# A change to a kernel

A Trainium2 kernel in raw Bass. Each change is traced through the code before it is run; then its result is given, and at the end why.

## The inputs

From the reference program:

~~~python
D_MODEL = 1024
BATCH = 1
SEQ = 512
DEPTH = 1
DEC_BATCH = 8
DEC_SEQ = 8
PAST_LEN = 2048
PAGE_SIZE = 128
A_GROUPS = ((128, 1), (512, 4), (2048, 16))
A_N_GROUPS = 3
A_HEADS = 8
A_HEAD_DIM = 64
A_WIDTH = A_HEADS * A_HEAD_DIM
A_STEPS = 128
A_BLOCK = 128
B_CHUNK = 128
B_GROUPS = 8
B_WIDTH = D_MODEL
B_GROUP_DIM = B_WIDTH // B_GROUPS
MOE_GROUPS = 4
MOE_EXPERTS_PER_GROUP = 4
MOE_EXPERTS = MOE_GROUPS * MOE_EXPERTS_PER_GROUP
MOE_TOP_K = 2
MOE_HIDDEN = 512
EPS = 1e-6
IN_COLS = 3 * A_N_GROUPS * A_WIDTH + 2 * B_WIDTH + 2 * D_MODEL
kernel_name = 'hybrid_dilated_attn_sgu_hmoe_step'
_drawn_inputs = setup_inputs
def setup_inputs(seed: int = 0) -> dict:
    key = jax.random.key(seed)
    ks = iter(jax.random.split(key, 40))
    def nrm(shape, scale):
        return jax.random.normal(next(ks), shape, jnp.float32) * scale
    L, D = DEPTH, D_MODEL
    x_prompt = nrm((BATCH, SEQ, D), 1.0)
    x_sample = nrm((DEC_BATCH, DEC_SEQ, D), 1.0)
    cache_kv_w128 = nrm((L, DEC_BATCH, min(A_GROUPS[0][0], PAST_LEN), 2, A_HEADS, A_HEAD_DIM), 1.0)
    cache_kv_w512 = nrm((L, DEC_BATCH, min(A_GROUPS[1][0], PAST_LEN), 2, A_HEADS, A_HEAD_DIM), 1.0)
    cache_kv_w2048 = nrm((L, DEC_BATCH, min(A_GROUPS[2][0], PAST_LEN), 2, A_HEADS, A_HEAD_DIM), 1.0)
    c_prompt = nrm((BATCH, D), 1.0)
    c_sample = nrm((DEC_BATCH, D), 1.0)
    return {
        'x_prompt': x_prompt,
        'x_sample': x_sample,
        'cache_kv_w128': cache_kv_w128,
        'cache_kv_w512': cache_kv_w512,
        'cache_kv_w2048': cache_kv_w2048,
        'c_prompt': c_prompt,
        'c_sample': c_sample,
        'w_ada': nrm((L, D, 6 * D), 0.5 * D ** -0.5),
        'b_ada': nrm((L, 6 * D), 0.02),
        'norm1_g': 1.0 + nrm((L, D), 0.05),
        'norm2_g': 1.0 + nrm((L, D), 0.05),
        'w_in': nrm((L, D, IN_COLS), D ** -0.5),
        'sgu_ln_g': 1.0 + nrm((L, B_WIDTH), 0.05),
        'sgu_ln_b': nrm((L, B_WIDTH), 0.02),
        'sgu_w': jnp.tril(nrm((L, B_GROUPS, B_CHUNK, B_CHUNK), B_CHUNK ** -0.5)),
        'sgu_b': 1.0 + nrm((L, B_GROUPS, B_CHUNK), 0.1),
        'w_pa': nrm((L, A_WIDTH, D), A_WIDTH ** -0.5),
        'w_pb': nrm((L, B_WIDTH, D), B_WIDTH ** -0.5),
        'w_o': nrm((L, D, D), D ** -0.5),
        'w_route_group': nrm((L, D, MOE_GROUPS), D ** -0.5),
        'b_route_group': nrm((L, MOE_GROUPS), 0.01),
        'w_route_expert': nrm((L, MOE_GROUPS, D, MOE_EXPERTS_PER_GROUP), D ** -0.5),
        'b_route_expert': nrm((L, MOE_GROUPS, MOE_EXPERTS_PER_GROUP), 0.01),
        'w_gate': nrm((L, MOE_EXPERTS, D, MOE_HIDDEN), D ** -0.5),
        'w_up': nrm((L, MOE_EXPERTS, D, MOE_HIDDEN), D ** -0.5),
        'w_down': nrm((L, MOE_EXPERTS, MOE_HIDDEN, D), MOE_HIDDEN ** -0.5),
        'normf_g': 1.0 + nrm((D,), 0.05),
        'w_ada_final': nrm((D, 2 * D), 0.5 * D ** -0.5),
        'b_ada_final': nrm((2 * D,), 0.02),
    }
def setup_inputs(seed=0):
    import zlib
    import numpy as np
    out = dict(_drawn_inputs(seed))
    spreads = {}
    factors = {'cache_kv_w128': 5.943,
     'cache_kv_w512': 2.905,
     'norm2_g': 3.394,
     'sgu_ln_b': 2.753,
     'sgu_b': 4.274,
     'b_route_group': 8.0,
     'b_route_expert': 8.0,
     'cache_kv_w2048': 4.329}
    for name, (base, spread) in spreads.items():
        noise = np.random.default_rng([zlib.crc32(name.encode()), seed]).standard_normal(out[name].shape)
        drawn = base * np.exp(spread * noise) if base else spread * noise
        out[name] = __import__('jax').numpy.asarray(drawn.astype(out[name].dtype))
    for name, factor in factors.items():
        out[name] = (out[name] * factor).astype(out[name].dtype)
    return out
~~~

## The kernel

This version passes the check below. Parts that the changes do not touch are left out, as marked.

~~~python
from contextlib import ExitStack
import numpy as np
import concourse.bass as bass
from concourse import mybir
F32 = mybir.dt.float32
F32R = mybir.dt.float32r
U32 = mybir.dt.uint32
ALU = mybir.AluOpType
ACT = mybir.ActivationFunctionType
AX = mybir.AxisListType
P = 128
D = 1024
KD = D // P
SEQ, NB, NT = 512, 8, 8
NS = NB * NT
TILES = 5
ROWS = [P] * 4 + [NS]
TOK = SEQ + NS
H, DH = 8, 64
AW = H * DH
# ... lines 21 to 23 left out
CH = 512
# ... lines 25 to 29 left out
SLOTS = 4
# ... lines 31 to 44 left out
    at = 0
# ... lines 46 to 115 left out
def copy_keys(tp, KT, kTs, wait_keys_read):
    def copy(eng, unit, b, x):
# ... lines 118 to 128 left out
        if tp.users[u] == "act":
            unit.activation(dst[:, :, 0:STEPS], src, ACT.Copy).then_inc(tp.done(u), 1)
# ... lines 131 to 133 left out
class Ring:
# ... lines 135 to 137 left out
        self.users, self.first = [], {}
    def stage(self, name, uses, user):
        self.first[name] = len(self.users)
        self.users += [user] * uses
    def bank(self, m):
        return self.banks[m % len(self.banks)]
    def wait_empty(self, pe, m):
        if m >= len(self.banks):
            self.wait_emptied(pe, m - len(self.banks))
    def wait_emptied(self, eng, m):
        user = self.users[m]
        eng.wait_ge(self.emptied[user], self.users[:m + 1].count(user))
    def wait_filled(self, eng, m):
        eng.wait_ge(self.filled, m + 1)
    def done(self, m):
        return self.emptied[self.users[m]]
def build(nc, t, out):
    ctx = ExitStack()
    with ctx:
        def sem(name):
            return ctx.enter_context(nc.semaphore(name))
# ... lines 159 to 161 left out
        HT0 = ring_w
        MIX0 = HT0 + 2 * KD * TOK
        WK0 = MIX0 + TILES * D
        KEPT0 = WK0 + WORK
        STAT0 = KEPT0 + 768 * 2 + 1536 + 2304
        base = -(-nc.sbuf_base // 32) * 32
# ... lines 168 to 171 left out
        def c_(name, rows=P):
            a, b = CST[name]
            return cst[0:rows, a:b]
        def shaped(v, shape):
            if len(shape) == 2:
                return v.rearrange("p (a b) -> p a b", a=shape[0])
            if len(shape) == 3:
                return v.rearrange("p (a b c) -> p a b c", a=shape[0], b=shape[1])
            if len(shape) == 4:
                return v.rearrange("p (a b c d) -> p a b c d", a=shape[0], b=shape[1], c=shape[2])
            return v
        def at(start, *shape):
            return shaped(arena[:, start:start + int(np.prod(shape))], shape)
        laid = {}
        def part(start, *shape):
            n = int(np.prod(shape))
            if (start, n) not in laid:
                laid[start, n] = nc.alloc_sbuf_tensor_at(f"part_{start}_{n}", [P, n], F32R, offset=base + 4 * start)
            return shaped(laid[start, n][:, :], shape)
        def parts(start, lo_start, *shape):
            return part(start, *shape), part(lo_start, *shape)
        def slot(n):
            return at((n % SLOTS) * SLOT, SLOT)
        def half_slot(n):
            first = (n % SLOTS) * SLOT
            return at(first, 4, CH), *parts(first + HALF, first, 4, CH)
        hT, hT_lo = parts(HT0, HT0 + KD * TOK, KD, TOK)
        h4_raw = at(HT0, KD, TOK)[:, :, SEQ:TOK]
        h4, h4_lo = parts(KEPT0, KEPT0 + KD * NS, KD, NS)
        mix = at(MIX0, TILES, D)
        qTs = kept[:, 0:768].rearrange("p (g j n) -> p g j n", g=3, j=4)
        kTs = kept[:, 768:1536].rearrange("p (g j n) -> p g j n", g=3, j=4)
# ... lines 204 to 210 stand in the diff
        ob4_raw = at(WK0, KD, TOK)[:, :, SEQ:TOK]
        sguw = at(WK0 + 12288, H, P)
        sguT = at(WK0 + 13312, H, P)
        sguTs = at(WK0 + 14336, H, NS)
        crow = at(MIX0, D)
        modrow = at(MIX0 + 1024, CH)
        modbias = at(MIX0 + 2048, CH)
        junk1 = at(MIX0 + 3072, D)
# ... lines 219 to 221 left out
        qT = at(MIX0 + 7168, 4, SEQ)
        kT = at(MIX0 + 9216, 4, SEQ)
# ... lines 224 to 285 left out
        ahead = [at(WK0 + 12288, 4, CH), at(TAIL0 + 2 * D, 4, CH)]
# ... lines 287 to 296 left out
        ss, rs, lnr = stat[:, 152:157], stat[:, 160:165], stat[:, 168:173]
# ... lines 298 to 302 left out
        const_in, x_in, c_in = sem("const_in"), sem("x_in"), sem("c_in")
        slot_in = [sem(f"slot_in{i}") for i in range(SLOTS)]
        mm_filled, mm_act, mm_dve = sem("mm_filled"), sem("mm_act"), sem("mm_dve")
        tp_filled, tp_act, tp_dve = sem("tp_filled"), sem("tp_act"), sem("tp_dve")
        act_step, dve_step, pool_step = sem("act_step"), sem("dve_step"), sem("pool_step")
        silu_done = sem("silu_done")
        hi_done, lo_done = sem("hi_done"), sem("lo_done")
        turned_hi = sem("turned_hi")
        row_out, mod_in = sem("row_out"), [sem(f"mod_in{n}") for n in range(2)]
        ada_read, ada_out = sem("ada_read"), sem("ada_out")
        samples_read = sem("samples_read")
        rowbias_in = [sem(f"rowbias_in{n}") for n in range(2)]
        q_zero, gain_used = sem("q_zero"), sem("gain_used")
        bias_zero, mix_out, mix_back = sem("bias_zero"), sem("mix_out"), sem("mix_back")
# ... lines 317 to 324 stand in the diff
        vnew_in = [sem(f"vnew_in{i}") for i in range(2)]
        q_spread, kt_read, s_max, s_exp, p_ready = (sem(n) for n in (
            "q_spread", "kt_read", "s_max", "s_exp", "p_ready"))
        def pair(name):
            return [sem(f"{name}{n}") for n in range(2)]
        half_in = [sem(f"half_in{n}") for n in range(MOE_SLOTS)]
        ahead_in = pair("ahead_in")
        idx_in, xg_in, dest_in, y_out = pair("idx_in"), pair("xg_in"), pair("dest_in"), pair("y_out")
        x_filled, x_hi, x_lo, gate_read, gate_filled, sg_done, up_read, up_filled, ac_done = (sem(n) for n in (
            "x_filled", "x_hi", "x_lo", "gate_read", "gate_filled", "sg_done", "up_read", "up_filled", "ac_done"))
        at_filled, at_hi, at_lo, y0_filled, y1_filled, y0_out, y1_out, e_hi, e_lo = (sem(n) for n in (
            "at_filled", "at_hi", "at_lo", "y0_filled", "y1_filled", "y0_out", "y1_out", "e_hi", "e_lo"))
        sq3, var3, sqrt3, y_done, y_final = (sem(n) for n in ("sq3", "var3", "sqrt3", "y_done", "y_final"))
        yg_in = [sem(f"yg_in{i}") for i in range(TILES)]
        x2_done, y_zero, y_zeroed, spread_done, y_gathered, y_gated = (sem(n) for n in (
            "x2_done", "y_zero", "y_zeroed", "spread_done", "y_gathered", "y_gated"))
        pool_turn = sem("pool_turn")
# ... lines 342 to 348 stand in the diff
        lgT_filled, lgT_out, before_done = sem("lgT_filled"), sem("lgT_out"), sem("before_done")
        hot_done, hot_filled, slot_ready = sem("hot_done"), sem("hot_filled"), sem("slot_ready")
        kv_out, abias_in, scored, exped, oin_in, lse_dif, lse_exp, oc_done = (
            sem(n) for n in ("kv_out", "abias_in", "scored", "exped",
                             "oin_in", "lse_dif", "lse_exp", "oc_done"))
# ... lines 354 to 364 stand in the diff
        mm.stage("u", 2 * TILES, "act")
        mm.stage("sgu", 2 * TILES, "dve")
        tp.stage("ob4", 2, "act")
        tp.stage("ob", 2 * (TILES - 1), "dve")
        mm.stage("gb", 2 * TILES, "act")
        mm.stage("pb", 2 * TILES, "dve")
        GT = [(g, i, [i - 1, i] if g == 0 and i else [i]) for g in range(3) for i in range(4)]
        for g in range(3):
            if g == 0:
                mm.stage("q0", TILES, "act")
            mm.stage(f"k{g}", TILES, "dve")
            mm.stage(f"w{g}", TILES, "act")
# ... lines 377 to 422 left out
        w_in, w_ada, w_adaf = t["w_in"][0], t["w_ada"][0], t["w_ada_final"]
        ADA_COLS = 4 * CH
        ada = [(w_ada, t["b_ada"][0], G) for G in range(3)] + [(w_adaf, t["b_ada_final"], 0)]
        QKV = 3 * 3 * AW
        stream, S0 = [], {}
# ... lines 428 to 434 left out
        def put_chunks(name, last, w, js, between=None):
            for j, pair_ in zip(js, last):
                for m, h in zip(pair_, halves(w, j)):
                    put(name, [m], h)
                    split[-1] = True
                    if between is not None:
                        put_ada(between, 1)
# ... lines 442 to 447 left out
        def projected(name, n=1):
            return [(bank_of(name, j, 0), mm.first[name] + TILES * j + TILES - 1) for j in range(n)]
        def tile_by_tile(name):
            last = projected(name, 2)
            return [(last[0][1],) * 2, last[1]]
        def quarters(m):
            return [(mm.bank(m)[64 * q:64 * q + NS, 256 * q:256 * q + 256], slice(256 * q, 256 * q + 256)) for q in range(2)]
        def put_ada(G, count):
            w, _, col = ada[G]
            for _ in range(count):
                k = len(S0.get(f"ada{G}", []))
# ... lines 459 to 465 stand in the diff
        for g in range(3):
            for j, x in enumerate("qkw"):
                put_chunks(f"{x}{g}", projected(f"{x}{g}"), w_in, [3 * j + g], between=g + 1)
            put_ada(g + 1, 2)
        caches = [t[f"cache_kv_w{w}"][0] for w in WINS]
        def keys_of(b, kv, g):
            c = caches[g][b].rearrange("(c r) kv h d -> c r kv (h d)", r=DILS[g])
            return c[:, 0:NC_CLS[g], kv, :]
        def kv_slots(b, kv, last):
            put(f"{'KV'[kv]}{b}", last, [(slice(0, 1), keys_of(b, kv, 0)), (slice(1, 5), keys_of(b, kv, 1))],
                [(slice(0, 8), keys_of(b, kv, 2))])
        for b in range(NB + 1):
# ... lines 478 to 487 left out
        slot_total, totals = [], [0] * SLOTS
# ... lines 489 to 510 left out
        def wait_slot_read(eng, n):
            last = slot_last[n]
            if isinstance(last, tuple):
                eng.wait_ge(ada_read if last[0] == "ada" else tp_filled, last[1] + 1)
            else:
                eng.wait_ge(mm_filled, last + 1)
# ... lines 517 to 523 left out
        def wait_keys_read(eng, n):
            b, x = divmod(n, XT)
            quad = [x < x1_ for _, x1_ in QUADS].index(True)
            if quad == 3:
                eng.wait_ge(mm_filled, mm.first[f"ss{b}"] + 1)
            else:
                eng.wait_ge(kt_read, 3 * b + quad + 1)
        def store_rows(eng, G):
            eng.wait_ge(ada_out, G + 1)
            for j in range(4):
                r, at_ = 4 * (G - 1) + j, 32 * j
                cols = slice((r % 6) * CH, (r % 6 + 1) * CH)
                eng.dma_start(modp[r // 6:r // 6 + 1, cols], row_a[at_:at_ + 1, :]).then_inc(row_out, 16)
                eng.dma_start(mods[r // 6].rearrange("(b t) n -> b t n", t=NT)[:, :, cols],
                              row_a[at_ + 1:at_ + 9, :].unsqueeze(1).to_broadcast([NB, NT, CH])).then_inc(row_out, 16)
        def load_modulation(eng, norm):
            eng.wait_ge(row_out, 32 * (8, 12)[norm])
            for v, which in enumerate((2, 0, 1)):
                cols = slice(v * D, (v + 1) * D)
                eng.dma_start(mod[:, which, 0, :], modp[norm:norm + 1, cols].partition_broadcast(P)).then_inc(mod_in[norm], 16)
# ... lines 544 to 549 stand in the diff
                if split[n]:
                    sp.dma_start(half_slot(n)[0], src).then_inc(slot_in[n % SLOTS], 16)
                else:
                    for part_, a in src if isinstance(src, list) else [(slice(0, src.shape[1]), src)]:
                        dst = slot(n).rearrange("p (k n) -> p k n", n=a.shape[-1])[:, part_, :]
                        sp.dma_start(dst, a).then_inc(slot_in[n % SLOTS], 16)
                for G in range(1, 4):
                    if n == S0[f"ada{G}"][-1] + SLOTS + 1:
                        store_rows(sp, G)
            def load(w, e, at_, h):
                src = w[bass.ds(e, 1)] if at_ < 4 else w[bass.ds(e, 1), :, h * CH:(h + 1) * CH]
                src = src.rearrange("a (k p) n -> p (a k) n", p=P)
                src = src[:, 4 * h:4 * h + 4, :] if at_ < 4 else src
                sp.dma_start(expert_half(at_ + h)[0], src).then_inc(half_in[at_ + h], 16)
            for at_ in range(3):
                last = max(n for n in range(N_SLOTS) if n % SLOTS == at_)
                wait_slot_read(sp, last)
                load(t[("w_gate", "w_up")[at_ // 2]][0], 0, at_ - at_ % 2, at_ % 2)
            sp.wait_ge(mm_filled, mm.first["wo"] + 2 * TILES)
            for h in range(2):
                load(t["w_down"][0], 0, 4, h)
            sp.wait_ge(mm_filled, mm.first["lgT"] + TILES - 1)
            load(t["w_up"][0], 0, 2, 1)
            def next_pair(w, at_, read, n, e):
                for h in range(2):
                    sp.wait_ge(read[h], n)
                    load(w, e, at_, h)
            gate1 = t["w_gate"][0][1].rearrange("(k p) n -> p k n", p=P)
            sp.dma_start(ahead[0], gate1[:, 0:4, :]).then_inc(ahead_in[0], 16)
            sp.wait_ge(h2_out, 16 * TILES)
            sp.dma_start(ahead[1], gate1[:, 4:8, :]).then_inc(ahead_in[1], 16)
            for par in range(2):
                sp.wait_ge(xg_in[par], 16)
# ... lines 583 to 595 left out
            for i in range(TILES):
                sp.wait_ge(y_done, i + 1)
                dst = out["y_prompt"][i * P:(i + 1) * P, :] if i < 4 else out["y_sample"]
                sp.dma_start(dst, x1[0:ROWS[i], i, :]).then_inc(y_final, 16)
            sp.wait_ge(y_final, 16 * TILES)
        @block.gpsimd
        def _(pool):
# ... lines 603 to 611 stand in the diff
                    c0 = col * ADA_COLS + j * CH
                    pool.dma_start(dst[32 * j:32 * j + 9, :], b[c0:c0 + CH].rearrange("(a n) -> a n", a=1
                                                                                     ).partition_broadcast(9)
                                   ).then_inc(signal, 16)
            def row_biases(G):
                if G == 1:
                    pool.memset(rowbias, 0.0).then_inc(rowbias_zero, 1)
                    pool.wait_ge(rowbias_zero, 1)
                if G == 3:
                    pool.wait_ge(ada_out, 2)
                load_biases(rowbias[:, (G - 1) % 2, :], G, rowbias_in[(G - 1) % 2])
            pool.memset(modbias, 0.0).then_inc(bias_zero, 1)
            pool.wait_ge(bias_zero, 1)
            load_biases(modbias, 0, bias_in)
# ... lines 626 to 631 stand in the diff
            pool.dma_start(lnb, t["sgu_ln_b"].partition_broadcast(P)).then_inc(ln_in, 16)
            def add_shift(i, x, shift, scaled, done):
# ... lines 634 to 642 stand in the diff
                pool.dma_start(yd[r * P:(r + 1) * P, :], zeros).then_inc(y_zeroed, 16)
            for i in range(TILES):
                add_shift(i, mix[:, i, :], lnb, vn_scaled, vn_done)
            pool.wait_ge(vn_done, TILES)
            pool.dma_start(out["sgu_v"], mix[0:NS, 4, :]).then_inc(vout, 16)
            for i in range(TILES):
                mm.wait_emptied(pool, bank_of("pb", 1, i))
                pool.dma_start(mixd[i * P:i * P + ROWS[i], :], mix[0:ROWS[i], i, :]).then_inc(mix_out, 16)
            for g in range(3):
                if g == 0:
                    pool.wait_ge(mm_filled, mm.first["pb"] + 10)
                row_biases(g + 1)
                for kind in ((0, 1), (2,), (3,))[g]:
                    if kind < 2:
                        if kind == 0:
                            pool.wait_ge(mm_filled, mm.first["pb"] + 10)
# ... lines 659 to 665 left out
                for part, src in ((0, kn), (1, vn)):
                    for i in range(4):
                        if g == 0 and i < 3:
                            continue
                        rows = kvp if g == 0 else rows_of(kvp, g, i)
                        pool.dma_start(rows[:, part * AW:(part + 1) * AW], src[:, i, :]).then_inc(kv_out, 16)
                pool.dma_start(kvs[:, 0:AW], kn[0:NS, 4, :]).then_inc(kv_out, 16)
                pool.dma_start(kvs[:, AW:2 * AW], vs[0:NS, g, :]).then_inc(kv_out, 16)
                for i in range(4):
                    if g == 2 and i == 3:
                        pool.wait_ge(mm_filled, mm.first["s23"] + 2)
# ... lines 677 to 685 left out
            for b in range(NB):
                if b >= 2:
                    pool.wait_ge(mm_filled, mm.first[f"so{b - 2}"] + 1)
# ... lines 689 to 691 left out
            pool.wait_ge(mm_filled, mm.first[f"ss{NB - 1}"] + 1)
            pool.dma_start(gain, t["norm2_g"].partition_broadcast(P)).then_inc(gain_in, 16)
# ... lines 694 to 699 left out
            pool.dma_start(brt[:, 0:4], t["b_route_group"].partition_broadcast(P)).then_inc(rt_in, 16)
            pool.dma_start(brt[:, 4:20], t["b_route_expert"].rearrange("a g e -> a (g e)").partition_broadcast(P)).then_inc(rt_in, 16)
            pool.wait_ge(row_out, 32 * 8)
            pool.dma_start(shift9[0:1, :], modp[0:1, D:2 * D]).then_inc(shift_in, 16)
            pool.dma_start(shift9[1:9, :], mods[0].rearrange("(b t) n -> b t n", t=NT)[:, 0, D:2 * D]).then_inc(shift_in, 16)
            tp.wait_filled(pool, tp.first[f"ot{NB - 1}"])
            pool.dma_start(mix[:, 0:4, :], mixd[0:SEQ].rearrange("(i p) n -> p i n", p=P)).then_inc(mix_back, 16)
            pool.dma_start(mix[0:NS, 4, :], mixd[SEQ:TOK]).then_inc(mix_back, 16)
            load_modulation(pool, 0)
            mm.wait_emptied(pool, mm.first["pa"] + 9)
            pool.dma_start(x1[:, 0:4, :], t["x_prompt"][0].rearrange("(i p) d -> p i d", p=P)).then_inc(x1_in, 16)
            pool.dma_start(x1[0:NS, 4, :], t["x_sample"].rearrange("b t d -> (b t) d")).then_inc(x1_in, 16)
# ... lines 712 to 715 left out
            pool.dma_start(gain, t["normf_g"].rearrange("(a n) -> a n", a=1).partition_broadcast(P)).then_inc(gain_in, 16)
            pool.wait_ge(h2_out, 16 * TILES)
            for e in range(3):
# ... lines 719 to 721 left out
                pool.indirect_dma_start(xg[:, e % 2, :], None, h2d, bass.IndirectOffsetOnAxis(
                    ap=slot_hot[:, e:e + 1], axis=0), bounds_check=TOK - 1, oob_is_err=False).then_inc(xg_in[e % 2], 16)
# ... lines 724 to 729 left out
            for par in range(2):
                pool.dma_start(yd[2 * TOK + par:2 * TOK + par + 1, :], h2d[par:par + 1, :]).then_inc(y_out[par], 16)
# ... lines 732 to 775 left out
        def _(pe):
            used = [0]
            def slot_wait(n):
                pe.wait_ge(slot_in[n % SLOTS], slot_total[n])
            def transposes(first, u, n, pieces):
                tp.wait_empty(pe, first + u)
                bank = tp.bank(first + u)
                for k, a in enumerate(pieces):
                    ins = nc.tensor.transpose(bank[0:a.shape[-1], k * n:k * n + a.shape[0]], a,
                                              c_("ident", a.shape[0])[:, 0:a.shape[0]])
                ins.then_inc(tp_filled, 1)
# ... lines 787 to 805 left out
            def project(name, lhs, j, g=0, ada_from=None, ahead=(None, None), at_=(1, 1), between=None):
                for half in range(2):
                    tiles = range(4) if paired(name, j) else range(TILES)
                    for i in tiles:
                        if i == at_[half] and ahead[half] is not None:
                            samples_product(*ahead[half], 1 - half)
                        half_product(name, lhs, j, g, half, i)
                        if between is not None:
                            between(half, i)
                    if ada_from is not None:
                        ada_step(g + 1, ada_from + half)
            def samples_product(name, j, lhs, half):
                n = S0[name][2 * j + half]
                slot_wait(n)
                raw, _, _ = half_slot(n)
                m = bank_of(name, j, 4)
                if half == 0:
                    mm.wait_empty(pe, m)
                for k in range(4):
                    for out_, cols in quarters(m):
                        ins = nc.tensor.matmul(out_, lhs[:, 4 * half + k, :], raw[:, k, cols],
                                               start=(half == 0 and k == 0), stop=(half == 1 and k == 3))
                ins.then_inc(samples_read if half == 0 else mm_filled, 1)
            def half_product(name, lhs, j, g, half, i):
# ... lines 830 to 835 left out
                for k in range(4):
                    hi, lo = ((x[:, 4 * half + k, SEQ:TOK] if i == 4 else perm(x[:, 4 * half + k, :], g, i))
                              for x in lhs) if i < 4 or name == "wo" else (h4[:, 4 * half + k, :], h4_lo[:, 4 * half + k, :])
                    three_passes(mm.bank(m)[0:ROWS[i], :], hi, lo, w_hi[:, k, :], w_lo[:, k, :],
                                 half == 0 and k == 0, half == 1 and k == 3)
                if half == 1:
                    tally(mm_filled)
            def turn_and_project(turned, src, name, lhs, ready):
                for i in range(TILES + 1):
                    if i < TILES:
                        ready(i)
# ... lines 847 to 878 stand in the diff
                transposes(tp.first["sgu"], half, P, [sguw[:, 4 * half + k, :] for k in range(4)])
            transposes(tp.first["sgu"], 2, H, [stat[0:H, 384:512]])
            tp.wait_emptied(pe, tp.first["sgu"] + 2)
            m = tp.first["rep"]
            tp.wait_empty(pe, m)
            nc.tensor.matmul(tp.bank(m)[0:NS, 0:NS], c_("rep", NT), sguT[0:NT, :, 0:NT], start=True, stop=True)
            nc.tensor.matmul(tp.bank(m)[0:NS, NS:NS + H], c_("rep", NT), sgubT[0:NT, :],
                             start=True, stop=True).then_inc(tp_filled, 1)
            project("u", H_PARTS, 0, ahead=(("u", 0, h4_raw), ("u", 1, h4_raw)), at_=(1, 2))
            project("u", H_PARTS, 1, ahead=(("u", 1, h4_raw), None))
            tp.wait_emptied(pe, tp.first["rep"])
            for i in range(TILES):
                pe.wait_ge(vn_done, i + 1)
                for half in range(2):
# ... lines 893 to 900 left out
                    ins.then_inc(mm_filled, 1)
# ... lines 902 to 918 left out
            def tile_scores(g, i, keys):
                for kk, kt in enumerate(keys):
                    for par in range(2):
# ... lines 922 to 928 left out
                        ins.then_inc(mm_filled, 1)
            def tile_values(g, i, keys):
# ... lines 931 to 947 left out
                ins.then_inc(mm_filled, 1)
# ... lines 949 to 951 left out
            for g in range(3):
# ... lines 953 to 972 left out
                if g < 2:
                    project(f"q{g + 1}", H_PARTS, 0, g=g + 1, ada_from=0, ahead=ahead_of(f"q{g + 1}", f"k{g + 1}"),
                            at_=(1, 3))
# ... lines 976 to 990 left out
                    nc.tensor.transpose(bank[:, g * P:(g + 1) * P], ssc[:, b % 2, g, 0:P], c_("ident"))
                pe.wait_ge(pn_ready, b + 1)
                nc.tensor.transpose(bank[0:3 * NT, 3 * P:4 * P], pnew, c_("ident")).then_inc(tp_filled, 1)
# ... lines 994 to 1100 left out
            nc.tensor.matmul(tp.bank(u)[:, 0:20], c_("selmod", 9)[:, 0:P], shift_lg9, start=True, stop=True)
            nc.tensor.matmul(tp.bank(u)[0:NS, 20:40], c_("selmod", 9)[:, P:P + NS], shift_lg9, start=True, stop=True
                             ).then_inc(tp_filled, 1)
# ... lines 1104 to 1153 left out
                    nc.tensor.matmul(ada_bank, c_("ident"), x1[:, 0, 0:CH], start=True, stop=True)
# ... lines 1155 to 1158 left out
            nc.tensor.matmul(tp.bank(m)[:, 0:80], c_("before"), mask.rearrange("p i e -> p (i e)"), start=True, stop=False)
# ... lines 1160 to 1176 left out
            ident = c_("ident")
# ... lines 1178 to 1252 left out
        def _(act):
            steps = [0]
            def own(ins):
                steps[0] += 1
                ins.then_inc(act_step, 1)
                act.wait_ge(act_step, steps[0])
# ... lines 1259 to 1263 left out
            def empty(ring, m, dst, n, func, scale=1.0, cols=CH, src=None):
                ring.wait_filled(act, m)
                nc.scalar.activation(dst, ring.bank(m)[0:n, 0:cols] if src is None else src, func,
                                     scale=scale).then_inc(ring.done(m), 1)
            parted = [0]
            def split_to(last):
                for n in range(parted[0], min(last + 1, N_SLOTS)):
                    if split[n]:
                        raw, hi, _ = half_slot(n)
                        act.wait_ge(slot_in[n % SLOTS], slot_total[n])
                        nc.scalar.activation(hi, raw, ACT.Copy).then_inc(hi_done, 1)
                    parted[0] = n + 1
            def turn_hi(first, u, n, dst):
                tp.wait_filled(act, first + u)
                nc.scalar.activation(dst, tp.bank(first + u)[:, 0:4 * n].rearrange("p (k n) -> p k n", k=4),
                                     ACT.Copy).then_inc(turned_hi, 1)
            def turn_in(first, u, n, dst):
                m = first + u
                empty(tp, m, dst, P, ACT.Copy, src=tp.bank(m)[:, 0:4 * n].rearrange("p (k n) -> p k n", k=4))
# ... lines 1283 to 1285 left out
            act.wait_ge(x_in, 32)
            act.wait_ge(stat_set, 1)
            for i in range(TILES):
                n = ROWS[i]
                if i:
                    act.wait_ge(sq_done, i)
                nc.scalar.activation(junk1[0:n, :], x0[0:n, i, :], ACT.Square,
# ... lines 1293 to 1311 stand in the diff
                    if i == 4 and paired(name, j):
                        empty_samples(bank_of(name, j, 4), dst[0:NS, 4, cols], func, scale)
                    else:
                        empty(mm, bank_of(name, j, i), dst[0:n, i, cols], n, func, scale)
            for j in range(2):
                split_to(S0["v"][3] + 2 * j)
                empty_tiles("v", j, mix, ACT.Gelu_apprx_tanh, slice(j * CH, (j + 1) * CH))
# ... lines 1319 to 1341 left out
            def exponentials(g, i, keys):
                nk, job, sc = len(keys), 4 * g + i, scs[i % 2]
                act.wait_ge(scored, job + 1)
                for hp in range(H):
                    ins = nc.scalar.activation(sc[:, hp, 0:nk * P], sc[:, hp, 0:nk * P], ACT.Exp,
                                               bias=oe[:, job % 3, AW + hp:AW + hp + 1],
                                               accum_out=oe[:, job % 3, AW + H + hp:AW + H + hp + 1])
                ins.then_inc(exped, 1)
            def turned(g, i, keys):
# ... lines 1351 to 1382 left out
            for b in range(NB + 2):
# ... lines 1384 to 1386 left out
                if b < NB:
                    for x in range(0, XT, 2):
                        key_copy(act, nc.scalar, b, x)
                    if b == 0:
                        act.wait_ge(lse_dif, 1)
                        nc.scalar.activation(fw, fw, ACT.Exp, scale=-1.0).then_inc(lse_exp, 1)
                if b >= 2:
                    u = tp.first[f"ot{b - 2}"]
                    tp.wait_filled(act, u)
                    nc.scalar.activation(oT[:, :, SEQ + (b - 2) * NT:SEQ + (b - 1) * NT],
                                         tp.bank(u)[:, 0:4 * NT].rearrange("p (j n) -> p j n", j=4),
                                         ACT.Copy).then_inc(tp_act, 1)
                if b < NB:
                    act.wait_ge(s_max, b + 1)
                    for g in range(3):
                        nc.scalar.activation(ssc[:, b % 2, g, :], ssc[:, b % 2, g, :], ACT.Exp,
                                             bias=snm[:, b % 2, g:g + 1],
# ... lines 1404 to 1426 left out
            def turned_z(i, half):
                ks = slice(4 * half, 4 * half + 4)
                turn_in(tp.first["z"], Z_ORDER.index((i, half)), ROWS[i],
                        zT[:, ks, i * P:(i + 1) * P] if i < 4 else zT_s[:, ks, :])
            def root(i):
# ... lines 1432 to 1437 left out
                nc.scalar.activation(rs[0:n, i:i + 1], ssb[0:n, i:i + 1], ACT.Sqrt, scale=1.0 / D,
                                     bias=vara[0:n, i:i + 1]).then_inc(sqrt2, 1)
# ... lines 1440 to 1475 left out
            def result(par, done, after, scale=1.0):
                act.wait_ge(y_out[par], after * 16)
                for c, (filled, out_) in enumerate(((y0_filled, y0_out), (y1_filled, y1_out))):
                    act.wait_ge(filled, done + 1)
                    nc.scalar.activation(yb[:, par, c * CH:(c + 1) * CH], psum[:, 5 + c, :], ACT.Copy,
                                         scale=scale).then_inc(out_, 1)
# ... lines 1482 to 1495 left out
            def ahead_high(h):
                act.wait_ge(ahead_in[h], 16)
                act.wait_ge((gate_read, gate_filled)[h], 1)
                nc.scalar.activation(expert_half(h)[1], ahead[h], ACT.Copy).then_inc(e_hi, 1)
# ... lines 1500 to 1524 left out
            for i in range(TILES):
# ... lines 1526 to 1531 left out
                nc.scalar.activation(rs[0:n, i:i + 1], rs[0:n, i:i + 1], ACT.Sqrt).then_inc(sqrt3, 1)
        @block.vector
        def _(dve):
            steps = [0]
            def own(ins):
                steps[0] += 1
                ins.then_inc(dve_step, 1)
                dve.wait_ge(dve_step, steps[0])
            V = nc.vector
            parted, turned_by_act = [0], [0]
            def split_to(last):
                for n in range(parted[0], min(last + 1, N_SLOTS)):
                    if split[n]:
                        raw, hi, lo = half_slot(n)
                        dve.wait_ge(hi_done, halves_to[n])
                        wait_samples_read(dve, n)
                        V.tensor_tensor(lo, raw, hi, ALU.subtract).then_inc(lo_done, 1)
                    parted[0] = n + 1
            def turn_lo(first, u, n, hi, lo, copies=1):
                turned_by_act[0] += copies
                dve.wait_ge(turned_hi, turned_by_act[0])
                V.tensor_tensor(lo, tp.bank(first + u)[:, 0:4 * n].rearrange("p (k n) -> p k n", k=4), hi,
                                ALU.subtract).then_inc(tp_dve, 1)
            def turn_tile_lo(name, i, hi, lo):
                for half in range(2):
                    ks, cols = slice(4 * half, 4 * half + 4), slice(i * P, i * P + ROWS[i])
                    turn_lo(tp.first[name], 2 * i + half, ROWS[i], hi[:, ks, cols], lo[:, ks, cols])
            V.memset(stat[:, 152:256], 1.0).then_inc(stat_set, 1)
            dve.wait_ge(stat_set, 1)
            own(V.memset(cT, 0.0))
            m = tp.first["c"]
# ... lines 1563 to 1596 stand in the diff
                tp.wait_filled(dve, m)
                V.tensor_tensor(sguT[:, 4 * half:4 * half + 4, :], tp.bank(m)[:, :].rearrange("p (g n) -> p g n", g=4),
                                c_("tril").unsqueeze(1).to_broadcast([P, 4, P]), ALU.mult).then_inc(tp_dve, 1)
            m = tp.first["sgu"] + 2
            tp.wait_filled(dve, m)
            V.tensor_copy(sgubT, tp.bank(m)[:, 0:H]).then_inc(tp_dve, 1)
            for i in (4, 0, 1, 2, 3):
# ... lines 1604 to 1617 left out
            V.tensor_tensor(sguTs[0:NS].rearrange("p g (b t) -> p g b t", b=NB),
                            tp.bank(m)[0:NS, 0:NS].rearrange("p (g t) -> p g t", g=H).unsqueeze(2).to_broadcast([NS, H, NB, NT]),
                            c_("blkt", NS).rearrange("p (b t) -> p b t", b=NB).unsqueeze(1).to_broadcast([NS, H, NB, NT]),
                            ALU.mult).then_inc(tp_dve, 1)
# ... lines 1622 to 1624 left out
            for i in range(TILES):
# ... lines 1626 to 1630 left out
                V.tensor_tensor(v, v, lng[0:n, :], ALU.mult).then_inc(vn_scaled, 1)
            split_to(S0["gb"][1])
            for i in range(TILES):
                n = ROWS[i]
                for half in range(2):
# ... lines 1636 to 1643 left out
                    ins.then_inc(mm_dve, 1)
            split_to(S0["gb"][2])
            dve.wait_ge(y_zeroed, 16 * (2 * TOK // P))
# ... lines 1647 to 1651 left out
            for j in range(2):
                split_to(S0["pb"][1 + 2 * j])
                for i in tile_order("pb", j):
# ... lines 1655 to 1663 left out
                    ins.then_inc(mm_dve, 1)
            def add_bias(g, i, keys):
# ... lines 1666 to 1668 left out
                for kk in range(nk):
                    for par in range(2):
# ... lines 1671 to 1673 left out
                        V.tensor_tensor(sc[:, 4 * par:4 * par + 4, kk * P:(kk + 1) * P],
                                        mm.bank(m)[:, :].rearrange("p (j n) -> p j n", j=4),
                                        abias[:, kind, 4 * par:4 * par + 4, :], ALU.add).then_inc(mm_dve, 1)
# ... lines 1677 to 1864 left out
            own(V.tensor_tensor(fold, c_("ident")[:, 0:20], c_("ident")[:, 32:52], ALU.add))
            own(V.tensor_tensor(fold, fold, c_("ident")[:, 64:84], ALU.add))
            own(V.tensor_tensor(fold, fold, c_("ident")[:, 96:116], ALU.add))
# ... lines 1868 to 2026 left out
                    V.tensor_scalar(spread[:, k, i, :], c_("ident"), w[:, i:i + 1], None, ALU.mult)
# ... lines 2028 to 2084 left out
~~~

## The check

Each version is built for the chip and then run in the instruction-level simulator with its race detector on. The run must end, and the outputs must be finite and agree with the reference within bounds. A version can fail by a data race, a semaphore race, a deadlock, NaN or inf, wrong values, a read of memory that it has not written, or a refusal by the build. The simulator fills memory that was never written with NaN and refuses most reads of bytes that still belong to an earlier tile. The race detector takes semaphore waits and drains, with what follows from them, as order. Queue order serves between TensorE's matmuls and transposes, except in the row-tile case below; on another engine it does not order a compute instruction's write after an earlier compute instruction's read, whatever the distance. It also counts as data races, when nothing orders them, two engines on one PSUM bank and 32-partition quadrant, reads included; two matmuls from different row tiles of one tiling mode into one bank and quadrant; and two Pool instructions in which different Q7 cores both read or both write the same 16 partitions, the cores being counted from each operand's start partition. A wait on an engine's compute instruction covers its earlier compute instructions. Most reads of SBUF or PSUM bytes last written under another tensor's name are refused, padding included.

## Change 1, to the kernel above

~~~diff
--- before.py
+++ after.py
@@ -204,7 +204,10 @@
         vs = kept[:, 1536:3072].rearrange("p (g n) -> p g n", g=3)
         oT = kept[:, 3072:5376].rearrange("p (j n) -> p j n", j=4)
         mod = at(WK0, 3, 2, D)
-        gain1 = at(WK0 + 4096, D)
+        gain_rows, gainT = at(WK0 + 4096, P)[0:KD, :], at(WK0 + 4096 + P, KD)
+        modT = at(WK0 + 4096 + P + KD, 2, KD, 9)
+        h_raw = at(HT0 + KD * TOK, KD, TOK)
+        h_part, h_part_lo = ([part(HT0 + (v * KD + k) * TOK, SEQ) for k in range(KD)] for v in range(2))
         lng, lnb = at(WK0 + 5120, D), at(WK0 + 6144, D)
         x0 = at(WK0 + 7168, TILES, D)
         obT, obT_lo = parts(WK0, KEPT0, KD, TOK)
@@ -317,8 +320,10 @@
         bias_in, rowbias_zero = sem("bias_in"), sem("rowbias_zero")
         o_out = [sem(f"o_out{i}") for i in range(3)]
         stat_set = sem("stat_set")
-        gain_in, sq_done, var_done, sqrt_done, hn_done = (sem(n) for n in (
-            "gain_in", "sq_done", "var_done", "sqrt_done", "hn_done"))
+        gain_in, sq_done, var_done, sqrt_done, x_scaled = (sem(n) for n in (
+            "gain_in", "sq_done", "var_done", "sqrt_done", "x_scaled"))
+        h_set, h_hi, h_lo, h4_set, h4_hi, h4_lo_set = (sem(n) for n in (
+            "h_set", "h_hi", "h_lo", "h4_set", "h4_hi", "h4_lo_set"))
         sgu_in, ln_in, lnvar, lnsqrt, vn_done, vout = (sem(n) for n in (
             "sgu_in", "ln_in", "lnvar", "lnsqrt", "vn_done", "vout"))
         sb_in, pn_ready = sem("sb_in"), sem("pn_ready")
@@ -342,7 +347,7 @@
         x1_in, x1_done, h2_done, rt_in, rt_exp_in, rt_exp, mask_done, rows_done, zero_out, tok_out = (
             sem(n) for n in ("x1_in", "x1_done", "h2_done", "rt_in", "rt_exp_in", "rt_exp", "mask_done", "rows_done",
                              "zero_out", "tok_out"))
-        hn_scaled, vn_scaled = sem("hn_scaled"), sem("vn_scaled")
+        vn_scaled = sem("vn_scaled")
         sq2, var2, sqrt2 = sem("sq2"), sem("var2"), sem("sqrt2")
         h2_out, wrt_zero, shift_in = sem("h2_out"), sem("wrt_zero"), sem("shift_in")
         z_done, sqa = pair("z_done"), sem("sqa")
@@ -354,11 +359,9 @@
         mm = Ring([psum[:, b, :] for b in range(5)], mm_filled, mm_act, mm_dve)
         ada_bank = psum[:, 5, :]
         tp = Ring([psum[:, b, :] for b in (6, 7)], tp_filled, tp_act, tp_dve)
-        tp.stage("c", 1, "dve")
-        for s in range(2):
-            mm.stage(f"shift{s}", 2, "act")
-            mm.stage(f"scale{s}", 2, "dve")
-        tp.stage("h", 2 * TILES, "dve")
+        tp.stage("c", 2, "dve")
+        tp.stage("h", 2 * TILES, "act")
+        tp.stage("mod", 1, "dve")
         mm.stage("v", 2 * TILES, "act")
         tp.stage("sgu", 3, "dve")
         tp.stage("rep", 1, "dve")
@@ -459,7 +462,7 @@
                 put(f"ada{G}", [("ada", KD * G + k)],
                     w[k * P:(k + 1) * P, col * ADA_COLS:(col + 1) * ADA_COLS].unsqueeze(1))
         put_ada(0, KD)
-        put_chunks("v", tile_by_tile("v"), w_in, [QKV // CH + 2 + j for j in range(2)])
+        put_chunks("v", projected("v", 2), w_in, [QKV // CH + 2 + j for j in range(2)])
         put_chunks("u", projected("u", 2), w_in, [QKV // CH + j for j in range(2)])
         put_chunks("gb", projected("gb", 2), w_in, [QKV // CH + 6 + j for j in range(2)])
         put_chunks("pb", projected("pb", 2), t["w_pb"][0], range(2))
@@ -544,6 +547,8 @@
                 eng.dma_start(mod[0:NS, which, 1, :], mods[norm, :, cols]).then_inc(mod_in[norm], 16)
         @block.sync
         def _(sp):
+            sp.dma_start(x0[:, 0:4, :], t["x_prompt"][0].rearrange("(i p) d -> p i d", p=P)).then_inc(x_in, 16)
+            sp.dma_start(x0[0:NS, 4, :], t["x_sample"].rearrange("b t d -> (b t) d")).then_inc(x_in, 16)
             for n, src in enumerate(stream):
                 if n >= SLOTS:
                     wait_slot_read(sp, n - SLOTS)
@@ -603,9 +608,7 @@
             pool.dma_start(crow[0:1, :], t["c_prompt"]).then_inc(c_in, 16)
             pool.dma_start(crow[1:1 + NB, :], t["c_sample"]).then_inc(c_in, 16)
             pool.dma_start(cst[:, :], t["consts"]).then_inc(const_in, 16)
-            pool.dma_start(x0[:, 0:4, :], t["x_prompt"][0].rearrange("(i p) d -> p i d", p=P)).then_inc(x_in, 16)
-            pool.dma_start(x0[0:NS, 4, :], t["x_sample"].rearrange("b t d -> (b t) d")).then_inc(x_in, 16)
-            pool.dma_start(gain1, t["norm1_g"].partition_broadcast(P)).then_inc(gain_in, 16)
+            pool.dma_start(gain_rows, t["norm1_g"].rearrange("a (k p) -> (a k) p", p=P)).then_inc(gain_in, 16)
             def load_biases(dst, G, signal):
                 _, b, col = ada[G]
                 for j in range(4):
@@ -626,6 +629,7 @@
             pool.dma_start(slots_d, t["empty_slots"]).then_inc(zero_out, 16)
             pool.dma_start(tok_u.rearrange("p k i a -> p (k i a)"), t["token_places"]).then_inc(zero_out, 16)
             pool.wait_ge(zero_out, 32)
+            pool.wait_ge(slot_in[S0["v"][1] % SLOTS], slot_total[S0["v"][1]])
             pool.dma_start(sguw, t["sgu_w"][0].rearrange("g t s -> t g s")).then_inc(sgu_in, 16)
             pool.dma_start(stat[0:H, 384:512], t["sgu_b"][0]).then_inc(sgu_in, 16)
             pool.dma_start(lng, t["sgu_ln_g"].partition_broadcast(P)).then_inc(ln_in, 16)
@@ -634,9 +638,7 @@
                 n = ROWS[i]
                 pool.wait_ge(scaled, i + 1)
                 nc.gpsimd.tensor_tensor(x[0:n, :], x[0:n, :], shift[0:n, :], ALU.add).then_inc(done, 1)
-            mm.wait_emptied(pool, mm.first["shift1"] + 1)
-            for i in range(TILES):
-                add_shift(i, x0[:, i, :], mod[:, 0, i // 4, :], hn_scaled, hn_done)
+            mm.wait_filled(pool, mm.first["v"])
             nc.gpsimd.memset(zeros, 0.0).then_inc(y_zero, 1)
             pool.wait_ge(y_zero, 1)
             for r in range(2 * TOK // P):
@@ -847,32 +849,40 @@
                         for half in range(2):
                             transposes(tp.first[turned], 2 * i + half, ROWS[i],
                                        [src[0:ROWS[i], i, (4 * half + k) * P:(4 * half + k + 1) * P] for k in range(4)])
-                    if i == TILES and name == "v":
-                        tp.wait_emptied(pe, tp.first[turned] + 2 * TILES - 1)
-                        samples_product("v", 1, h4_raw, 0)
                     if i:
                         for half in range(2):
                             tp.wait_emptied(pe, tp.first[turned] + 2 * (i - 1) + half)
                             half_product(name, lhs, 0, 0, half, i - 1)
-            def spread_rows(rows):
+            def turn_rows(rows):
+                m = tp.first["mod"]
                 pe.wait_ge(ada_out, 1)
-                for s in range(2):
-                    w = (P, NS)[s]
-                    for j in range(4):
-                        m = mm.first[f"shift{s}"] + j
-                        mm.wait_empty(pe, m)
-                        r = slice(32 * j, 32 * j + 9)
-                        nc.tensor.matmul(mm.bank(m)[0:w, :], c_("selmod")[r, s * P:s * P + w], rows[r, :],
-                                         start=True, stop=True).then_inc(mm_filled, 1)
+                tp.wait_empty(pe, m)
+                for q in range(4):
+                    ins = nc.tensor.transpose(tp.bank(m)[:, q * P:(q + 1) * P], rows[:, q * P:(q + 1) * P], c_("ident"))
+                ins.then_inc(tp_filled, 1)
             pe.wait_ge(const_in, 16)
             pe.wait_ge(silu_done, 1)
             transposes(tp.first["c"], 0, 9, [crow[0:9, k * P:(k + 1) * P] for k in range(KD)])
             tp.wait_emptied(pe, tp.first["c"])
+            pe.wait_ge(gain_in, 16)
+            transposes(tp.first["c"], 1, KD, [gain_rows])
             for k in range(KD):
                 ada_step(0, k)
-            spread_rows(modrow)
+                if k >= KD - TILES:
+                    i = k - (KD - TILES)
+                    pe.wait_ge(x_scaled, i + 1)
+                    for half in range(2):
+                        transposes(tp.first["h"], 2 * i + half, ROWS[i],
+                                   [x0[0:ROWS[i], i, (4 * half + q) * P:(4 * half + q + 1) * P] for q in range(4)])
+            turn_rows(modrow)
             H_PARTS = (hT, hT_lo)
-            turn_and_project("h", x0, "v", H_PARTS, lambda i: pe.wait_ge(hn_done, i + 1))
+            def rows_ready(half, i):
+                if half == 0 and i == 3:
+                    pe.wait_ge(h4_lo_set, 1)
+                if half == 0 and i == 4:
+                    pe.wait_ge(h_lo, KD)
+            pe.wait_ge(h_lo, KD // 2)
+            project("v", H_PARTS, 0, ahead=(None, ("v", 1, h4_raw)), at_=(4, 4), between=rows_ready)
             project("v", H_PARTS, 1, ahead=(("v", 1, h4_raw), ("u", 0, h4_raw)))
             pe.wait_ge(sgu_in, 32)
             for half in range(2):
@@ -1293,19 +1303,22 @@
                                      accum_out=ss[0:n, i:i + 1]).then_inc(sq_done, 1)
             act.wait_ge(var_done, 1)
             nc.scalar.activation(rs, rs, ACT.Sqrt).then_inc(sqrt_done, 1)
-            for s in range(2):
-                w = (P, NS)[s]
-                for j in range(2):
-                    m = mm.first[f"shift{s}"] + j
-                    empty(mm, m, mod[0:w, 0, s, j * CH:(j + 1) * CH], w, ACT.Copy)
-            split_to(S0["v"][3])
             for i in range(TILES):
                 for half in range(2):
-                    if i < 4:
-                        turn_hi(tp.first["h"], 2 * i + half, P, hT[:, 4 * half:4 * half + 4, i * P:(i + 1) * P])
-                    else:
-                        turn_hi(tp.first["h"], 2 * i + half, NS, h4_raw[:, 4 * half:4 * half + 4, :])
-                        turn_hi(tp.first["h"], 2 * i + half, NS, h4[:, 4 * half:4 * half + 4, :])
+                    ks = slice(4 * half, 4 * half + 4)
+                    turn_in(tp.first["h"], 2 * i + half, ROWS[i],
+                            h_raw[:, ks, i * P:(i + 1) * P] if i < 4 else h4_raw[:, ks, :])
+            split_to(S0["v"][0])
+            tp.wait_emptied(act, tp.first["mod"])
+            for k in range(KD):
+                x = h_raw[:, k, 0:SEQ]
+                own(nc.scalar.activation(x, x, ACT.Identity, scale=modT[:, 1, k, 0:1], bias=modT[:, 0, k, 0:1]))
+                nc.scalar.activation(h_part[k], x, ACT.Copy).then_inc(h_hi, 1)
+                if k == KD // 2 - 1:
+                    act.wait_ge(h4_set, 1)
+                    nc.scalar.activation(h4, h4_raw, ACT.Copy).then_inc(h4_hi, 1)
+                    split_to(S0["v"][1])
+            split_to(S0["v"][3])
             def empty_tiles(name, j, dst, func, cols, scale=1.0):
                 for i in tile_order(name, j):
                     n = ROWS[i]
@@ -1563,34 +1576,43 @@
             dve.wait_ge(const_in, 16)
             tp.wait_filled(dve, m)
             V.tensor_copy(cT[:, :, 0:9], tp.bank(m)[:, 0:KD * 9].rearrange("p (k n) -> p k n", n=9)).then_inc(tp_dve, 1)
+            tp.wait_filled(dve, m + 1)
+            V.tensor_copy(gainT, tp.bank(m + 1)[:, 0:KD]).then_inc(tp_dve, 1)
             dve.wait_ge(sq_done, TILES)
             V.tensor_scalar(rs, ss, 1.0 / D, EPS, ALU.mult, ALU.add).then_inc(var_done, 1)
             dve.wait_ge(sqrt_done, 1)
             own(V.reciprocal(rs, rs))
+            for i in range(TILES):
+                n = ROWS[i]
+                V.tensor_scalar(x0[0:n, i, :], x0[0:n, i, :], rs[0:n, i:i + 1], None, ALU.mult).then_inc(x_scaled, 1)
             dve.wait_ge(bias_in, 64)
             dve.wait_ge(ada_read, KD)
             V.tensor_tensor(modrow, ada_bank, modbias, ALU.add).then_inc(ada_out, 1)
-            dve.wait_ge(gain_in, 16)
-            for s in range(2):
-                w = (P, NS)[s]
-                for j in range(2):
-                    m = mm.first[f"scale{s}"] + j
-                    mm.wait_filled(dve, m)
-                    col = slice(j * CH, (j + 1) * CH)
-                    V.scalar_tensor_tensor(out=mod[0:w, 1, s, col], in0=mm.bank(m)[0:w, :], scalar=1.0,
-                                           in1=gain1[0:w, col], op0=ALU.add, op1=ALU.mult).then_inc(mm_dve, 1)
-            mm.wait_emptied(dve, mm.first["scale1"] + 1)
-            for i in range(TILES):
-                n, s = ROWS[i], i // 4
-                V.scalar_tensor_tensor(out=x0[0:n, i, :], in0=x0[0:n, i, :], scalar=rs[0:n, i:i + 1],
-                                       in1=mod[0:n, 1, s, :], op0=ALU.mult, op1=ALU.mult).then_inc(hn_scaled, 1)
-                if i:
-                    turn_tile_lo("h", i - 1, hT, hT_lo)
-                if i < 2:
-                    split_to(S0["v"][i])
-            for half in range(2):
-                ks = slice(4 * half, 4 * half + 4)
-                turn_lo(tp.first["h"], 2 * (TILES - 1) + half, NS, h4[:, ks, :], h4_lo[:, ks, :], copies=2)
+            m = tp.first["mod"]
+            tp.wait_filled(dve, m)
+            shifts, scales = (tp.bank(m).rearrange("p (q v c n) -> p v c q n", q=4, v=2, c=2)[:, v, :, :, 0:9] for v in range(2))
+            modT4 = modT.rearrange("p v (c q) n -> p v c q n", c=2)
+            own(V.scalar_tensor_tensor(out=modT4[:, 1], in0=scales, scalar=1.0,
+                                       in1=gainT.rearrange("p (c q) -> p c q", c=2).unsqueeze(3).to_broadcast([P, 2, 4, 9]),
+                                       op0=ALU.add, op1=ALU.mult))
+            V.tensor_copy(modT4[:, 0], shifts).then_inc(tp_dve, 1)
+            split_to(S0["v"][0])
+            def rows_low(k):
+                dve.wait_ge(h_hi, k + 1)
+                V.tensor_tensor(h_part_lo[k], h_raw[:, k, 0:SEQ], h_part[k], ALU.subtract).then_inc(h_lo, 1)
+            for k in range(KD // 2):
+                rows_low(k)
+            tp.wait_emptied(dve, tp.first["mod"])
+            tp.wait_emptied(dve, tp.first["h"] + 2 * TILES - 1)
+            rows4 = h4_raw.rearrange("p k (b t) -> p k b t", b=NB)
+            shift4, scale4 = (modT[:, v, :, 1:9].unsqueeze(3).to_broadcast([P, KD, NB, NT]) for v in range(2))
+            own(V.tensor_tensor(rows4, rows4, scale4, ALU.mult))
+            V.tensor_tensor(rows4, rows4, shift4, ALU.add).then_inc(h4_set, 1)
+            dve.wait_ge(h4_hi, 1)
+            V.tensor_tensor(h4_lo, h4_raw, h4, ALU.subtract).then_inc(h4_lo_set, 1)
+            split_to(S0["v"][1])
+            for k in range(KD // 2, KD):
+                rows_low(k)
             split_to(S0["u"][0])
             for half in range(2):
                 m = tp.first["sgu"] + half
~~~

### Trace

1. The hunks in order:
- The layout drops `gain1` and adds `gain_rows`, `gainT`, `modT` (WK0+4096 on), `h_raw` (arena, over hT_lo), and per-k F32R tensors `h_part`, `h_part_lo`.
- Semaphores: `hn_done` and `hn_scaled` go; `x_scaled`, `h_set`, `h_hi`, `h_lo`, `h4_set`, `h4_hi`, `h4_lo_set` come.
- Rings: `c` has 2 tp uses, `h` is emptied by ACT, `mod` has one tp use, and the shift/scale mm stages go.
- `v` slot release uses `projected`.
- The `x0` loads move from Pool to SP.
- Pool loads gain as [8,128], waits for v's second half slot, and drops the shift adds.
- PE transposes gain, x0 and the modulation rows, then runs `project("v", ...)`.
- ACT evacuates h, applies the affine per k and writes the high parts.
- DVE builds modT, the low parts, the affine on h4_raw and h4_lo.

2. Ring numbering. tp: c = 0,1; h = 2..11; mod = 12; sgu = 13..15. Banks alternate 6,7. Use 1 (gain) goes to bank 7, use 0 to bank 6, and PE waits until DVE has emptied use 0, so there is no conflict. `h` use 2 waits for use 0, use 3 for use 1, both DVE. Use 12 waits for use 10, the ninth ACT evacuation. Every count is derived from the ring.

3. Modulation indices. modrow row 32j+n holds chunk j. The transpose of block q puts column 512j+128q+p at bank column 128q+32j+n. With j=2v+c, `"p (q v c n)"` with q=4, v=2, c=2 gives n=32, and k=4c+q matches `"p v (c q) n"`. For j=0,1 that is shift, for j=2,3 scale. `gainT` column k holds gain 128k+p. The values are right: (1+scale)*gain, then x*scale+shift. x0 was already multiplied by rs.

4. Start order. Could PE hang in `pe.wait_ge(x_scaled, i + 1)` inside the ada loop? x_scaled needs `sq_done`, `sqrt_done` and x_in (the first DMAs on SP), and DVE's two copies of c. None needs a later ada step. DVE waits for `ada_read` only after all five scalings. ACT evacuates h meanwhile. This closes.

5. Is ACT's in-place `activation(x, x, ACT.Identity ...)` ordered after its own `turn_in` writes of h_raw? There is no own-wait between. PE's `tp.wait_empty` for use 12 covers uses 2..10, and so all of tiles 0..3; mod's tp_filled reaches DVE, whose tp_dve ACT waits on in `tp.wait_emptied(act, tp.first["mod"])`. Only use 11 is outside, and it writes h4_raw. DVE waits for that use with `tp.wait_emptied(dve, tp.first["h"] + 2 * TILES - 1)`. The order follows.

6. The ACT–DVE handshake. At k=0 `own` waits for x, then the copy posts h_hi=1 and DVE writes low 0. At k=3 ACT posts h_hi=4 and waits for h4_set; DVE needs only h_hi 4 before making h4_set. ACT then writes h4, DVE waits for h4_hi and posts h4_lo_set. ACT splits v[1], then goes to k=4..7; DVE splits v[1] and follows to h_lo=8. DVE's split of v[0] needs ACT's, issued before ACT's mod wait. No cycle appears.

7. PE in project v, j=0. It starts at h_lo 4 and reads k 0..3. After half 0 tile 3, `rows_ready` waits for h4_lo_set; after tile 4, for h_lo 8, before k 4..7. The old loop ran tile 4 for j=0, so tile 4 is among the tiles provided `paired("v", 0)` is false; its definition is left out. The samples product of v1 comes at half 1, tile 4; its bank is use 5, bank 0 if sample tiles come first or another v0 bank otherwise, emptied by ACT, which waits on nothing later than v[3]'s slot. This closes.

8. Slots. v is n=8..11 after eight ada slots. v[0] is released through a half-1 fill of v0, after all half-0 reads in program order. Pool's wait for v[1]'s load only delays the sgu loads; v[1] needs ada slot 5 read, independent of Pool's later work.

9. Pool's memset after `mm.wait_filled(pool, mm.first["v"])`: `zeros` has its place in left-out lines. The wait follows PE's h_lo 8 and h4_lo_set, hence all reads of modT, x0 and h_raw in this stage. It is ordered after those reads wherever in that area it lies.

10. Legality. `scalar_tensor_tensor` has one PSUM tensor and one SBUF tensor, with three free dims; the kernel's `sguTs` product has the same rank for tensor_tensor. ACT takes scale and bias as [P,1] operands, which the Trainium skill's ScalarE page allows. All start at partition 0.

11. Names. Who writes the bytes the matmuls read? `H_PARTS = (hT, hT_lo)`, and `half_product` reads `perm(x[:, 4 * half + k, :], g, i)` from those. hT is `part(HT0, KD, TOK)`, key (HT0, 4608), tensor `part_{HT0}_4608`. The new writes are `nc.scalar.activation(h_part[k], x, ACT.Copy)` and `V.tensor_tensor(h_part_lo[k], ...)`. h_part[k] is `part(HT0 + k*576, 512)`, key (HT0+576k, 512). Even for k=0 the key has n=512, not 4608, so `laid` gives another tensor, `part_{HT0}_512`. For v=1, k=0 it is `part_{HT0+4608}_512` against hT_lo's `part_{HT0+4608}_4608`.

12. Does anything write those bytes under hT or hT_lo first? The removed `turn_hi(... hT ...)` and `turn_tile_lo("h", i - 1, hT, hT_lo)` were the printed writers, and neither remains. Addresses and values agree: row k starts at HT0+576k, columns 0:512. The check, however, refuses most reads of bytes last written under another tensor's name.

13. Are the other new aliases consistent? h_raw is written and read as arena, then low 0..7 overlays it exactly, each k after its last h_raw read. h4_raw stays arena; the h_part rows of 512 do not touch columns 512:576. h4 and h4_lo keep their one name. modT, gainT and gain_rows are all arena. Only the hT/hT_lo reads cross names.

14. Weighing. Order, counts, indices and banks close. The one fault is the name crossing, met on every schedule at the first v product, tile 0, k=0, where PE reads `hT` bytes last written as `part_{HT0}_512`. By the check's rule that read is refused. What remains uncertain is how strictly an address alias with identical bytes is treated. The forecast is a refused read of another tensor's data.

Verdict before the run: it reads memory that it has not written, or goes out of bounds (chance of passing: 36 in 100).

### Result

The version was refused by the build.

~~~text
AssertionError: scalar_tensor_tensor: in0 lowers to [[4096, 128], [32, 2], [128, 4], [1, 9]], which has 3 free dimensions of more than one element; the compiler back end takes at most two besides the partition dimension (contiguous dimensions merge: slice or rearrange the operand so that they do, or issue one scalar_tensor_tensor per outer index) (the compiler back end: "ScalarTensorTensor instruction requires 2D or 3D inputs")
  line 2104, in kernel: build(nc, t, named)
  line 1546, in build: @block.vector
  line 1595, in _: own(V.scalar_tensor_tensor(out=modT4[:, 1], in0=scales, scalar=1.0,
~~~

## Trying a fix

The message names `in0` of the `scalar_tensor_tensor` that builds the scale half of `modT`: partition [4096, 128], then free dimensions [32, 2], [128, 4], [1, 9]. These are c, q and n of `scales`. Transposed block q starts at column 128q, and chunk c at 32c in it, so no two merge, and that instruction takes two free dimensions. Change 1 brought the operand in. Step 10 passed it on the precedent of `sguTs`, which is a `tensor_tensor`. One product per c leaves [128, 4] and [1, 9], without moving the transposed columns. The other new multi-dimensional operands belong to `tensor_copy` and `tensor_tensor`. The build stopped before the name crossing of steps 11 and 12 could show; by the check's rule it is a second fault, so `h_part` and `h_part_lo` become slices of `hT` and `hT_lo`.

~~~diff
--- before.py
+++ after.py
@@ -208,5 +208,5 @@
         modT = at(WK0 + 4096 + P + KD, 2, KD, 9)
         h_raw = at(HT0 + KD * TOK, KD, TOK)
-        h_part, h_part_lo = ([part(HT0 + (v * KD + k) * TOK, SEQ) for k in range(KD)] for v in range(2))
+        h_part, h_part_lo = ([x[:, k, 0:SEQ] for k in range(KD)] for x in (hT, hT_lo))
         lng, lnb = at(WK0 + 5120, D), at(WK0 + 6144, D)
         x0 = at(WK0 + 7168, TILES, D)
@@ -1593,7 +1593,8 @@
             shifts, scales = (tp.bank(m).rearrange("p (q v c n) -> p v c q n", q=4, v=2, c=2)[:, v, :, :, 0:9] for v in range(2))
             modT4 = modT.rearrange("p v (c q) n -> p v c q n", c=2)
-            own(V.scalar_tensor_tensor(out=modT4[:, 1], in0=scales, scalar=1.0,
-                                       in1=gainT.rearrange("p (c q) -> p c q", c=2).unsqueeze(3).to_broadcast([P, 2, 4, 9]),
-                                       op0=ALU.add, op1=ALU.mult))
+            for c in range(2):
+                own(V.scalar_tensor_tensor(out=modT4[:, 1, c], in0=scales[:, c], scalar=1.0,
+                                           in1=gainT[:, 4 * c:4 * c + 4].unsqueeze(2).to_broadcast([P, 4, 9]),
+                                           op0=ALU.add, op1=ALU.mult))
             V.tensor_copy(modT4[:, 0], shifts).then_inc(tp_dve, 1)
             split_to(S0["v"][0])
~~~

Each product now has at most two free dimensions, and together the two cover the same eight columns of `modT`. Both finish through `own` before the copy posts `tp_dve`, so ACT's wait still covers them. The row slices keep addresses and sizes, and the matmuls read under the writing name. Low row k replaces only its own `h_raw` row, after its last use. Remaining risk lies in left-out lines, such as tile order or the place of `zeros`, and in the three-free-dimension copy; passing is somewhat likelier than not. Chance of passing: 66 in 100.

The patched version was refused by the build.

~~~text
DOES NOT COMPILE: (TensorTensor: I-7971)Source Kernel "kernel:"File "kernel.py",line 1603 [INTERNAL_ERROR] [NCC_IBIR228] State buffer allocation failed: total size of tensors that need to be allocated in state buffer to execute I-7971 exceeds state buffer per-partition capacity.
Total accessed bytes per partition: 243688
Tensor details:
arena: 206816 Bytes per Partition and total of: 26472448 Bytes in SB
part_16384_4608_49: 18432 Bytes per Partition and total of: 2359296 Bytes in SB
part_20992_4608_50: 18432 Bytes per Partition and total of: 2359296 Bytes in SB
SB partition size: 229376
[cut]
~~~

### A second try, on top of the first

The first fault is gone: the products for `modT` build. The new refusal comes from the first try's slices and was not hidden. The message counts the tensors that one TensorTensor touches: `arena` 206816 bytes per partition and two parts of 4608 elements at 18432 each. They sum to 243680, the total given is 243688, and the limit is 229376. The two parts are `hT` and `hT_lo`, so the instruction is the subtraction in `rows_low`, with `h_raw` in `arena`. With the 512-element tensors of change 1 the sum was 206816 + 2 * 2048, but their names were not those that the matmuls read. This repair keeps `hT` and `hT_lo` as the written names and takes `arena` out. `h_raw` therefore gets an F32 tensor of its own at the same address; every printed access goes through it. The message is cut after its first lines.

~~~diff
--- before.py
+++ after.py
@@ -207,5 +207,5 @@
         gain_rows, gainT = at(WK0 + 4096, P)[0:KD, :], at(WK0 + 4096 + P, KD)
         modT = at(WK0 + 4096 + P + KD, 2, KD, 9)
-        h_raw = at(HT0 + KD * TOK, KD, TOK)
+        h_raw = shaped(nc.alloc_sbuf_tensor_at("h_raw", [P, KD * TOK], F32, offset=base + 4 * (HT0 + KD * TOK))[:, :], (KD, TOK))
         h_part, h_part_lo = ([x[:, k, 0:SEQ] for k in range(KD)] for x in (hT, hT_lo))
         lng, lnb = at(WK0 + 5120, D), at(WK0 + 6144, D)
~~~

The subtraction now touches three tensors of 18432 bytes, 55296 in all, far below the limit. The ACT copy touches two of them. `h_raw` is F32, so the affine result is not rounded before the subtraction, and its bytes are written and read under one name until low row k replaces them. `h4_lo` still pairs `arena` with two parts of 2048 bytes, which fits. A fault behind the refusal, in left-out tile order or in numbers, remains possible. Chance of passing: 70 in 100.

The patched version passed the check.

The run confirms that both refusals are gone; the patched version was not run on a chip. The patch cures both faults for the check and keeps the whole change. The `own` around each product adds a wait that the later copy's `tp_dve` made needless. In the first try, "chunk c at 32c in it" leaves out the start of the scale half: with v = 1 the chunks stand at 64 + 32c, and the step of 32 between them is right. Its "eight columns of `modT`" are the eight values of k, with nine entries each. The first try gave the other multi-dimensional operands to `tensor_copy` and `tensor_tensor`; `nc.scalar.activation(h4, h4_raw, ACT.Copy)` has them too.

## Why change 1 failed

The build decides the case: this instruction takes at most two free dimensions besides the partition dimension, counted after contiguous ones merge. The limit comes from its message. Before the change, the printed `scalar_tensor_tensor` calls in this stage read `mm.bank(m)[0:w, :]` and `x0[0:n, i, :]`, with one free dimension each.

The second refusal belongs to the first try's slices. Its rule is that the build adds up the whole tensors that one instruction touches, however small the slices, and holds the sum against one partition of SBUF.

On a chip. The build refuses this version, so no program exists and nothing reaches a chip.

The trace in hindsight. Step 10 is wrong: it counted "three free dims" and closed the operand on the precedent of `sguTs`, assuming that one instruction's limit holds for another. The steps that follow from step 3's rearrange, 32, 128 and 1 over counts 2, 4 and 9, would have shown that nothing merges. Step 14's claim that "The one fault is the name crossing" fails with step 10.

Steps 11, 12 and 14 forecast a refused read of `hT` and `hT_lo` under other names. No run reached it: the build stopped first, and the first try renamed the rows before the simulator ran. The patched version lacks that crossing, so its pass does not show that the crossing alone would have failed.

To carry over. When a change gives `scalar_tensor_tensor` an operand with more than one free dimension, write out each operand's steps and counts, merge what is contiguous, and compare the free dimensions left with that instruction's own limit, not with that of `tensor_tensor`. When an operand moves to another tensor's name, add up the full sizes of the tensors that the instruction then touches, and hold the sum against one partition of SBUF.
